# A change to a kernel

A Trainium2 kernel in raw Bass. Each change is traced through the code before it is run; then its result is given, and at the end why.

## The inputs

From the reference program:

~~~python
D_MODEL = 1024
BATCH = 1
SEQ = 256
DEPTH = 1
ATT_HEADS = 8
ATT_KV_HEADS = 2
ATT_HEAD_DIM = 64
ATT_GROUP = ATT_HEADS // ATT_KV_HEADS
WINDOW = 128
ATT_BLOCK = 128
RET_HEADS = 4
RET_KEY_DIM = 128
RET_VAL_DIM = 256
RET_CHUNK = 128
D_FF = -(-8 * D_MODEL // (3 * 256)) * 256
EPS = 1e-6
ATT_Q_W = ATT_HEADS * ATT_HEAD_DIM
ATT_KV_W = ATT_KV_HEADS * ATT_HEAD_DIM
RET_QK_W = RET_HEADS * RET_KEY_DIM
RET_V_W = RET_HEADS * RET_VAL_DIM
IN_WIDTHS = (ATT_Q_W, ATT_KV_W, ATT_KV_W, RET_QK_W, RET_QK_W, RET_V_W, RET_V_W, D_MODEL, D_MODEL)
D_IN = sum(IN_WIDTHS)
CHUNK = 64
MIX_A_WIDTH = D_MODEL // 2
MIX_B_WIDTH = D_MODEL - MIX_A_WIDTH
A_GROUPS = 8
A_GROUP_DIM = MIX_A_WIDTH // A_GROUPS
A_BLOCK = 128
B_HEADS = 8
B_HEAD_DIM = MIX_B_WIDTH // B_HEADS
B_LEFT_CHUNKS = 8
B_BAND = (B_LEFT_CHUNKS + 1) * CHUNK
REL_CLIP = 128
PEER_HEADS = 8
PEER_NKEYS = 128
PEER_EXPERTS = PEER_NKEYS * PEER_NKEYS
PEER_QDIM = 256
PEER_HALF = PEER_QDIM // 2
PEER_TOPK = 16
def setup_inputs(seed=0):
    out = dict(first_inputs(seed))
    for name, value in second_inputs(seed + 1).items():
        if name != "x":
            out[name + "_2"] = value
    return out
def setup_inputs(seed=0):
    import zlib
    import numpy as np
    out = dict(_drawn_inputs(seed))
    spreads = {}
    factors = {'norm_mix': 3.041,
     'att_sinks': 9.862,
     'ret_gn_gain': 6.869,
     'norm_ffn': 3.694,
     'ln_mix_g_2': 3.991,
     'gmlp_norm_g_2': 20.04,
     'q_norm_g_2': 8.0,
     'k_norm_g_2': 8.0,
     'rel_bias_2': 22.477,
     'ln_ffn_g_2': 64.0,
     'gmlp_b_s_2': 3.485}
    for name, (base, spread) in spreads.items():
        noise = np.random.default_rng([zlib.crc32(name.encode()), seed]).standard_normal(out[name].shape)
        drawn = base * np.exp(spread * noise) if base else spread * noise
        out[name] = __import__('jax').numpy.asarray(drawn.astype(out[name].dtype))
    for name, factor in factors.items():
        out[name] = (out[name] * factor).astype(out[name].dtype)
    return out
~~~

## The kernel

This version passes the check below. Parts that the changes do not touch are left out, as marked.

~~~python
import math
from contextlib import ExitStack
import concourse.bass as bass
from concourse import mybir
def two_block_kernel(
    nc, x, x_t, w_in, att_sinks, w_att_o, w_ret_o, w_out, norm_ffn, w_gate, w_up, w_down,
    final_norm, seam_cols, w_in_2, gmlp_norm_g_2, gmlp_ws_t, rel_bias_2,
    w_out_2, ln_ffn_g_2, peer_w_query_2, peer_keys_t, peer_uv, out,
):
    f32, f32r, u32 = mybir.dt.float32, mybir.dt.float32r, mybir.dt.uint32
    ALU, ACT, AX = mybir.AluOpType, mybir.ActivationFunctionType, mybir.AxisListType
    ds = bass.ds
    P = 128
    S, D = x.shape[1], x.shape[2]
    TB = S // P
    KD = D // P
# ... lines 17 to 27 left out
    CHUNK = 512
# ... lines 29 to 38 left out
    def numbered(*groups):
        at, first = 0, {}
        for name, count in groups:
            first[name] = at
            at += count
# ... lines 44 to 50 stand in the diff
    SPLIT = numbered(("att", 2), ("ret", 4), ("merged", 4), ("norm2", 4), ("ff", 11), ("norm3", 4))
    MM = numbered(("s_att", 6), ("ret_s", 4), ("o_att", 2), ("ret_state", 2), ("ret_o", 4),
                  ("s_band", 6), ("o_band_0", 1), ("gate", 2), ("first_s", 1), ("o_band_1", 1), ("second_s", 1),
                  ("s_1_0", 1), ("s_2_0", 1), ("s_3_0", 1), ("s_1_1", 1), ("s_0_1", 1), ("s_2_1", 1), ("s_3_1", 1))
    RS = numbered(("norm1", 1), ("ret", 1), ("norm2", 2), ("final", 2), ("band", 1), ("gate", 1), ("norm4", 2))
    NORM = numbered(("norm2", 1), ("norm3", 1), ("norm4", 1))
# ... lines 57 to 65 stand in the diff
    FIRST_HEADS, LAST_HEADS = (0, 1, 4, 5), (2, 3, 6, 7)
    PROBS_AT = {(b, h0 + h): 4 * n + h * (b + 1) for n, (b, h0, hn) in enumerate(SCORE_JOBS) for h in range(hn)}
    G_RET, G_BS, G_Q, G_K, G_MIX, G_COLS = 0, 8, 16, 17, 18, 32
    SC_MIX, SC_AQ, SC_FFN, SC_FINAL, SC_IN2, SC_PEER, SC_COLS = 0, 2, 4, 6, 8, 10, 12
    SCALES = numbered(("norm1", 1), ("norm2", 2), ("final", 1), ("norm4", 2))
# ... lines 71 to 76 left out
    with ctx:
        def sb(name, shape, dt=f32):
            return ctx.enter_context(nc.sbuf_tensor(name, shape, dt))
        def sem(name):
            return ctx.enter_context(nc.semaphore(name))
        RAW, BIG, ARENA = 4 * 2048, TB * IN1 + 512, 12288
        AT_RAW = 0
        AT_BIG = AT_RAW + RAW
        AT_ARENA = AT_BIG + BIG
        AT_SPARE = AT_ARENA + ARENA
        AT_LATE = AT_SPARE + 2 * D
        AT_W = AT_LATE + 4096
        AT_EXTRA = AT_W + 8192
        AT_X = AT_EXTRA + CHUNK
        AT_HT = AT_X + TB * D
        SLAB = AT_HT + 2 * KD * S
        slab_at = nc.sbuf_base + (-nc.sbuf_base) % 32
        ctx.enter_context(nc.sbuf_tensor("slab", [P, SLAB], f32))
        def at(name, offset, shape, dt=f32):
            return nc.alloc_sbuf_tensor_at(name, shape, dt, offset=slab_at + 4 * offset)
        x_sb = at("x_sb", AT_X, [P, TB, D])
        hT = [at("hT_hi", AT_HT, [P, KD, S], f32r), at("hT_lo", AT_HT + KD * S, [P, KD, S], f32r)]
        mix_whole, norm_whole = at("mix_whole", AT_HT, [P, KD, S]), at("norm_whole", AT_HT + KD * S, [P, KD, S])
        gains_xT = sb("gains_xT", [P, G_COLS + TB * D])
        gains = gains_xT[:, 0:G_COLS]
        xn = gains_xT[:, G_COLS:G_COLS + TB * D].rearrange("p (b d) -> p b d", b=TB)
# ... lines 103 to 105 left out
        left_raw, right_raw = at("left_raw", AT_LATE, [P, 4, 2, CHUNK]), at("right_raw", AT_RAW + 4096, [P, 4, 2, CHUNK])
# ... lines 107 to 117 left out
        peer_row = at("peer_row", AT_BIG + 10240, [P, D])
# ... lines 119 to 127 left out
        ret_s = xn[:, 0, :].rearrange("p (h c i) -> p h c i", h=RH, c=TB)
        state = xn[:, 1, :].rearrange("p (h v) -> p h v", h=RH)
# ... lines 130 to 139 left out
        scales = sb("scales", [P, SC_COLS])
# ... lines 141 to 189 left out
        gemm = [ctx.enter_context(nc.psum_tensor(f"gemm{i}", [P, CHUNK], f32)) for i in range(4)]
        trb = [ctx.enter_context(nc.psum_tensor(f"trb{i}", [P, CHUNK], f32)) for i in range(2)]
# ... lines 192 to 203 left out
        left_landed, right_landed = [sem(f"left_landed{h}") for h in range(2)], [sem(f"right_landed{h}") for h in range(2)]
        query_landed = [[sem(f"query_landed{n}_{q}") for q in range(4)] for n in range(4)]
        left_filled, right_filled, query_filled = sem("left_filled"), sem("right_filled"), sem("query_filled")
        w_used = sem("w_used")
        g_filled = [sem("g_filled0"), sem("g_filled1")]
        g_free = [sem(f"g_free{i}") for i in range(4)]
        tr_hi = sem("tr_hi")
        tr_filled = sem("tr_filled")
        tr_out = [sem("tr_out0"), sem("tr_out1")]
# ... lines 213 to 216 left out
        normed = sem("normed")
# ... lines 218 to 267 left out
        def _(sp):
            def load_x(b):
                sp.dma_start(x_sb[:, b, :], x[0, b * P:(b + 1) * P, :]).then_inc(x_landed[b], 16)
            def load_xt(piece, k, n):
                cols = slice(G_COLS + k * S if k else 0, G_COLS + (k + n) * S)
                sp.dma_start(gains_xT[:, cols], x_t[:, cols]).then_inc(xt_landed[piece], 16)
# ... lines 274 to 343 left out
            sp.wait_ge(tr_filled, TR["qk_band"] + 4)
            for q in (0, 1):
                load_query(1, q)
            sp.wait_ge(tr_filled, TR["p_0"] + 2)
# ... lines 348 to 358 left out
            sp.dma_start(out[0, 0:P, :], xn[:, 0, :]).then_inc(stored, 16)
            for n in (1, 0):
# ... lines 361 to 364 left out
                sp.dma_start(out[0, P:2 * P, n * CHUNK:(n + 1) * CHUNK], xn[:, 1, n * CHUNK:(n + 1) * CHUNK]).then_inc(stored, 16)
            sp.wait_ge(stored, 16 * 3)
        @block.gpsimd
        def _(pool):
# ... lines 369 to 391 left out
            pool.wait_ge(tr_filled, TR["merged"] + 4)
# ... lines 393 to 408 left out
            for k in range(TOPK):
# ... lines 410 to 419 left out
                if k == 4:
                    pool.wait_ge(tr_filled, TR["p_1b"] + 2)
# ... lines 422 to 425 left out
                if k == 7:
                    pool.wait_ge(left_filled, TB)
# ... lines 428 to 448 left out
        def _(act):
            nc.scalar.preload_act_table(ACT.Sqrt)
            def hi(prev, par, landed_at, n=1024, quarters=range(4)):
                for q in quarters:
# ... lines 453 to 458 left out
                    nc.scalar.activation(w_split[0][:, q, 0:n], raw[:, par, q // 2, (q % 2) * n:(q % 2 + 1) * n], ACT.Copy).then_inc(hi_ready, 1)
            def hi_at(c, **kw):
                hi(c - 1, c % 2, landed(c), **kw)
            def squares(b, half, spill=None):
                cols = slice(half * CHUNK, (half + 1) * CHUNK)
                nc.scalar.activation(junk[:, 4 + 2 * b + half, :] if spill is None else spill, x_sb[:, b, cols], ACT.Square, scale=D ** -0.5,
                                     accum_out=ss[:, 2 * b + half:2 * b + half + 1]).then_inc(squared, 1)
            def scale_of(at):
                return lambda b: scales[:, at + b:at + b + 1]
# ... lines 468 to 477 left out
            def tile_out(c, par, b, dst, func=ACT.Copy, scale=1.0, width=CHUNK):
                act.wait_ge(g_filled[b], c + 1)
                nc.scalar.activation(dst, gemm[2 * par + b][:, 0:width], func, scale=scale).then_inc(g_free[2 * par + b], 1)
            def pairs_out(c, par, dst, scale):
                for b in range(TB):
                    act.wait_ge(g_filled[b], c + 1)
                    nc.scalar.activation(dst(b).rearrange("p (i g d) -> p g i d", i=PAIRS, g=2),
                                         gemm[2 * par + b][:].rearrange("p (g i d) -> p g i d", g=2, i=PAIRS), ACT.Copy,
                                         scale=scale(b)).then_inc(g_free[2 * par + b], 1)
            def chunk_out(c, par, dst, func=ACT.Copy, scale=1.0, width=CHUNK):
# ... lines 488 to 494 left out
            def tr_out_copy(n, dst, rows=P, scale=1.0, tiles=4):
                act.wait_ge(tr_filled, n + 1)
                nc.scalar.activation(dst, trb[n % 2][0:rows, :].rearrange("p (k t) -> p k t", k=tiles), ACT.Copy, scale=scale).then_inc(tr_out[n % 2], 1)
            def mm_out_copy(n, dst):
                act.wait_ge(mm_filled, n + 1)
                nc.scalar.activation(dst, mmb[n % 2][:], ACT.Copy).then_inc(mm_out[n % 2], 1)
            def hi_columns(name, jobs=range(4), dst=hT[0], gain=None):
                for n in jobs:
                    half, b = job_of(name, n)
                    t = TR[name] + n
                    act.wait_ge(tr_filled, t + 1)
                    if gain is None:
                        nc.scalar.activation(dst[:, 4 * half:4 * half + 4, b * P:(b + 1) * P],
                                             trb[t % 2][:].rearrange("p (k t) -> p k t", k=4), ACT.Copy).then_inc(tr_hi, 1)
                    else:
                        for k in range(4):
                            ins = nc.scalar.activation(dst[:, 4 * half + k, b * P:(b + 1) * P], trb[t % 2][:, k * P:(k + 1) * P], ACT.Copy,
                                                       scale=gains[:, gain + 4 * half + k:gain + 4 * half + k + 1])
                        ins.then_inc(tr_hi, 1)
            def values_whole(b):
                m = MM[f"o_band_{b}"]
                act.wait_ge(g_filled[b], C_U + 1)
                act.wait_ge(mm_filled, m + 1)
                nc.scalar.activation(mix_whole[:, 4:8, b * P:(b + 1) * P], mmb[m % 2][:].rearrange("p (k t) -> p k t", k=4), ACT.Copy).then_inc(mm_out[m % 2], 1)
            def mixed_whole(b):
# ... lines 520 to 525 stand in the diff
                act.wait_ge(squared, SQUARES["norm4"] + 2 * b + half)
                squares(b, half, late_junk[:])
            def norm_behind(name, c):
# ... lines 529 to 538 left out
            for q in range(4):
                if q < 3:
                    act.wait_ge(xt_landed[q], 16)
                for k in (2 * q, 2 * q + 1):
                    nc.scalar.activation(hT[0][:, k, :], xT[:, k, :], ACT.Copy, scale=gains[:, G_MIX + k:G_MIX + k + 1]).then_inc(xt_hi, 1)
                for k in (2 * q, 2 * q + 1):
                    act.wait_ge(first_landed[k], 16)
                    nc.scalar.activation(first_part_of(w_split[0], k), first_raw(k), ACT.Copy).then_inc(first_k_hi, 1)
# ... lines 547 to 590 left out
            for b in range(TB):
# ... lines 592 to 594 left out
                nc.scalar.activation(attT[0][:, :, b * P:(b + 1) * P], mmb[m % 2][:].rearrange("p (k t) -> p k t", k=4), ACT.Copy).then_inc(tr_hi, 1)
# ... lines 596 to 624 left out
            def ff_gate(c, par):
                for b in range(TB):
                    act.wait_ge(g_filled[b], c + 1)
                    nc.scalar.activation(ff_silu[:, par, b, :], gemm[2 * par + b][:, 0:256], ACT.Silu,
                                         scale=scales[:, SC_FFN + b:SC_FFN + b + 1]).then_inc(ff_silu_ready, 1)
            def ff_hi(f, par):
                p = (TR["ff"] + par) % 2
                act.wait_ge(tr_filled, f + (TR["ff"] + 1))
                nc.scalar.activation(ffT[0][:, ds(f * 2, 2), :].rearrange("p k t -> p (k t)"), trb[p][:], ACT.Copy).then_inc(tr_hi, 1)
# ... lines 634 to 656 left out
            for q in range(4):
                if q % 2 == 0:
                    act.wait_ge(w_landed[last % 2][q // 2], landed(last))
                nc.scalar.activation(w_split[0][:, q, CHUNK:2 * CHUNK], raw[:, last % 2, q // 2, (q % 2) * CHUNK:(q % 2 + 1) * CHUNK], ACT.Copy).then_inc(hi_ready, 1)
            def in2_hi(n, **kw):
                hi_at(C_IN2 + n, **kw)
            def squares_of(b, half, at, ready, count):
                act.wait_ge(ready, count)
# ... lines 665 to 689 left out
            def in2_out(n, func=ACT.Copy):
# ... lines 691 to 693 left out
            def key_columns(b):
                tr_out_copy(TR["qk_band"] + 2 * b + 1, kT2[:, :, b * P:(b + 1) * P], scale=gains[:, G_K:G_K + 1])
# ... lines 696 to 710 left out
            for b in range(TB):
                act.wait_ge(g_free[b], (C_IN2 + 2) // 2 + 1)
                nc.scalar.activation(xn[:, b, 0:HALF], proj2[:, b, HALF:D], ACT.Square, accum_out=ss[:, b:b + 1]).then_inc(squared, 1)
# ... lines 714 to 724 left out
            def gmlp_u(b):
                tile_out(C_IN2 + 4, 0, b, proj2[:, b, 0:HALF], ACT.Gelu_apprx_tanh, scale=scales[:, SC_IN2 + b:SC_IN2 + b + 1])
# ... lines 727 to 730 left out
            nc.scalar.preload_act_table(ACT.Gelu_apprx_tanh)
            gmlp_u(0)
            mixed_whole(0)
# ... lines 734 to 741 stand in the diff
            def half_query_out(filled, cols):
                act.wait_ge(query_filled, filled)
                nc.scalar.activation(first_row[:], gemm[2][:, cols], ACT.Copy, scale=query_scale(0)).then_inc(g_free[2], 1)
            def half_query_columns(name):
                t = TR[name]
                act.wait_ge(tr_filled, t + 1)
                nc.scalar.activation(first_t[:], trb[t % 2][:, 0:2 * P].rearrange("p (k t) -> p k t", k=2), ACT.Copy).then_inc(tr_out[t % 2], 1)
            def second_scores():
                m = MM["second_s"]
                act.wait_ge(mm_filled, m + 1)
                nc.scalar.activation(tk_work[:], mmb[m % 2][:, 0:2 * P], ACT.Copy).then_inc(mm_out[m % 2], 1)
            def queries_out(n, b):
                scaled("norm4", b + 1)
                act.wait_ge(query_filled, QUERY_FILLED[n, b])
                bank = QUERY_BANK[n, b][0]
                nc.scalar.activation(qp[:, b, :], gemm[bank][:], ACT.Copy, scale=query_scale(b)).then_inc(g_free[bank], 1)
# ... lines 758 to 765 left out
            scaled("norm4", 1)
            half_query_out(1, FIRST_COLS)
            half_query_columns("first_q")
# ... lines 769 to 779 left out
            def weigh(n, par, scaled_rows=True, exp_next=True, after={}):
                act.wait_ge(soft_ready, n + 1)
                for k in range(TOPK):
# ... lines 783 to 788 left out
                    nc.scalar.activation(wgt[par][:, k:k + 1], hid_g[par][:, k:k + 1], ACT.Copy, scale=g_soft[par][:, k:k + 1]).then_inc(wgt_done, 1)
                    act.wait_ge(wgt_done, n * TOPK + (k + 1))
                    nc.scalar.activation(diag[k % RING][:], ident[:], ACT.Copy, scale=wgt[par][:, k:k + 1]).then_inc(diag_ready, 1)
# ... lines 792 to 801 left out
            def whole(half):
                return lambda: normed_whole(half, 1)
            weigh(0, 0, scaled_rows=False, after={3: squared_half(0), 6: whole(0), 9: taken(1, 0), 11: turned(1, 0), 14: scored(1, 0)})
            weigh(1, 1, scaled_rows=False, after={5: squared_half(1), 8: whole(1), 11: taken(2, 0), 13: lambda: root_of("norm4", 1), 14: turned(2, 0)})
# ... lines 806 to 815 left out
            nc.scalar.activation(xn[:, 1, 0:CHUNK], gemm[1][:], ACT.Copy).then_inc(left_out, 1)
        @block.vector
        def _(dve):
# ... lines 819 to 828 left out
            def lo_columns(name, jobs=range(4), gain=None):
                for n in jobs:
# ... lines 831 to 833 left out
                    if gain is None:
                        V.tensor_tensor(hT[1][:, 4 * half:4 * half + 4, b * P:(b + 1) * P], trb[t % 2][:].rearrange("p (k t) -> p k t", k=4),
                                        hT[0][:, 4 * half:4 * half + 4, b * P:(b + 1) * P].bitcast(f32), ALU.subtract).then_inc(tr_out[t % 2], 1)
                    else:
# ... lines 838 to 842 left out
                        ins.then_inc(tr_out[t % 2], 1)
            def copy_out_tr(n, dst, src):
                dve.wait_ge(tr_filled, n + 1)
                V.tensor_copy(dst, src).then_inc(tr_out[n % 2], 1)
# ... lines 847 to 864 left out
            def variance(name, b):
                dve.wait_ge(squared, SQUARES[name] + (4 if b else 2 if name == "norm4" else 3))
                V.tensor_scalar(var[:, b:b + 1], ss[:, 2 * b:2 * b + 1], ss[:, 2 * b + 1:2 * b + 2], EPS, ALU.add, ALU.add).then_inc(var_ready, 1)
            def gained(b, half, row):
                cols = slice(half * CHUNK, (half + 1) * CHUNK)
                V.tensor_tensor(xn[:, b, cols], x_sb[:, b, cols], row[:, cols], ALU.mult).then_inc(normed, 1)
# ... lines 871 to 883 left out
            V.tensor_scalar(scales[:, SC_AQ:SC_AQ + TB], scales[:, SC_MIX:SC_MIX + TB], HD_SCALE, None, ALU.mult).then_inc(scale_ready, 1)
# ... lines 885 to 988 left out
            V.tensor_scalar(var[:, 0:TB * RH], mv[:, :, 1], EPS, None, ALU.add).then_inc(var_ready, 1)
# ... lines 990 to 1010 left out
            for n in range(2):
                if n == 1:
                    lo_at(14)
                for b in range(TB):
# ... lines 1015 to 1017 left out
                    V.tensor_tensor(ga, gemm[2 * n + b][:], ga, ALU.mult).then_inc(g_free[2 * n + b], 1)
            for n in range(2):
                lo_at(15 + n)
                for b in range(TB):
                    dve.wait_ge(g_filled[b], C_RET + n + 1)
                    gr = proj[:, b, GR + n * CHUNK:GR + (n + 1) * CHUNK]
                    V.tensor_tensor(gr, gemm[2 * n + b][:], gr, ALU.mult).then_inc(g_free[2 * n + b], 1)
                for b in range(TB):
                    dve.wait_ge(g_free[2 * n + b], (C_RET + n) // 2 + 1)
                    ga = proj[:, b, GA + n * CHUNK:GA + (n + 1) * CHUNK]
                    V.tensor_tensor(ga, ga, proj[:, b, GR + n * CHUNK:GR + (n + 1) * CHUNK], ALU.add).then_inc(merged_ready, 1)
# ... lines 1029 to 1067 left out
            def ff_lo(f, par):
                p = (TR["ff"] + par) % 2
                dve.wait_ge(tr_hi, f + (SPLIT["ff"] + 1))
                V.tensor_tensor(ffT[1][:, ds(f * 2, 2), :].rearrange("p k t -> p (k t)"), trb[p][:],
                                ffT[0][:, ds(f * 2, 2), :].rearrange("p k t -> p (k t)").bitcast(f32), ALU.subtract).then_inc(tr_out[p], 1)
# ... lines 1073 to 1101 left out
            def down_in(b, halves=range(2)):
                dve.wait_ge(g_filled[b], C_IN2)
                for n in halves:
                    xs = x_sb[:, b, n * CHUNK:(n + 1) * CHUNK]
                    V.tensor_tensor(xs, gemm[2 * n + b][:], xs, ALU.add).then_inc(g_free[2 * n + b], len([c for c in range(C_DOWN, C_IN2) if c % 2 == n]))
            def times_gain(b):
                dve.wait_ge(tr_filled, TR["norm3"] + 2 * b + 2)
                dve.wait_ge(squared, SQUARES["final"] + 2 * (b + 1))
                for n in range(2):
                    cols = slice(n * CHUNK, (n + 1) * CHUNK)
                    V.tensor_tensor(x_sb[:, b, cols], x_sb[:, b, cols], final_row[:, cols], ALU.mult).then_inc(final_ready, 1)
# ... lines 1113 to 1132 left out
            V.tensor_scalar(v, s2, EPS, None, ALU.add).then_inc(var_ready, 1)
            in2_lo(1, quarters=(3,))
            inverse_root(2, TB, RS["final"] + 1, dst=s2)
            V.tensor_tensor(scales[:, SC_IN2:SC_IN2 + TB], s2, first, ALU.mult).then_inc(scale_ready, 1)
# ... lines 1137 to 1143 left out
            V.tensor_scalar(var[:, 0:32], ss[:, 0:32], 1.0 / HD, EPS, ALU.mult, ALU.add).then_inc(var_ready, 1)
# ... lines 1145 to 1149 left out
            def query_band(b):
                t = TR["qk_band"] + 2 * b
                dve.wait_ge(tr_filled, t + 1)
                V.tensor_scalar(qT[:, :, b * P:(b + 1) * P], trb[t % 2][:].rearrange("p (i t) -> p i t", i=PAIRS),
                                gains[:, G_Q:G_Q + 1], HD_SCALE, ALU.mult, ALU.mult).then_inc(tr_out[t % 2], 1)
            def band_scores(jobs):
                for n in jobs:
# ... lines 1157 to 1159 left out
                    for h in range(hn):
                        ins = V.tensor_tensor_reduce(out=probs_of[b][:, h0 + h, :], in0=mmb[m % 2][:, h * w:(h + 1) * w],
                                                     in1=rel_toep[:, h0 + h, w - 1::-1] if w < 256 else rel_toep[:, h0 + h, ::-1], scale=1.0, scalar=-3.0e38,
                                                     op0=ALU.add, op1=ALU.max, accum_out=mx[:, b, h0 + h:h0 + h + 1])
# ... lines 1164 to 1177 left out
            V.tensor_scalar(var[:, 0:TB], ss[:, 0:TB], 1.0 / HALF, EPS, ALU.mult, ALU.add).then_inc(var_ready, 1)
# ... lines 1179 to 1192 left out
            def gate_out(n):
                m = MM["gate"] + n
                dve.wait_ge(mm_filled, MM["gate"] + 2)
                for b in range(TB):
                    ins = V.tensor_tensor(proj2[:, b, HALF + 4 * n * HD:HALF + 4 * (n + 1) * HD].rearrange("p (g c) -> p g c", g=4),
                                          mmb[m % 2][:].rearrange("p (g b c) -> p g b c", g=4, b=TB)[:, :, b, :],
                                          gains[:, G_BS + 4 * n:G_BS + 4 * n + 4].unsqueeze(2).to_broadcast([P, 4, HD]), ALU.add)
# ... lines 1200 to 1203 left out
            def gated(b):
                for n in range(2):
                    dve.wait_ge(mm_out[(MM["gate"] + n) % 2], (MM["gate"] + n) // 2 + 1)
                dve.wait_ge(g_free[b], (C_IN2 + 4) // 2 + 1)
# ... lines 1208 to 1219 stand in the diff
            band_scores((4, 5))
            in2_lo(4, quarters=(2,))
            band_max(1, 6)
# ... lines 1223 to 1227 left out
            band_probs(1, 0, 2)
            gate_out(0)
            gate_out(1)
# ... lines 1231 to 1237 stand in the diff
            def settled(in_loop):
                me.settle()
                if in_loop:
                    dve.sem_inc(dve_held, 1)
            def selection(n, par, scores=(), in_place=False):
                halves = [slice(a * P, (a + 1) * P) for a in range(2)]
# ... lines 1244 to 1248 left out
                def first_tops():
                    for bank, count in scores:
                        dve.wait_ge(mm_out[bank], count)
# ... lines 1252 to 1260 left out
                def second_numbers():
# ... lines 1262 to 1264 left out
                    me.put(V.tensor_tensor(cand[:].rearrange("p (i j) -> p i j", i=TOPK), tk_top[:, 0, :].unsqueeze(2).to_broadcast([P, TOPK, TOPK]),
                                           tk_top[:, 1, :].unsqueeze(1).to_broadcast([P, TOPK, TOPK]), ALU.add))
# ... lines 1267 to 1283 left out
                def experts():
# ... lines 1285 to 1287 left out
                    me.link(V.tensor_reduce(picked[:], hits[:], axis=AX.X, op=ALU.add))
                    V.scalar_tensor_tensor(out=expert[par][:], in0=picked[:, 0, :], scalar=float(NKEYS), in1=picked[:, 1, :],
                                           op0=ALU.mult, op1=ALU.add).then_inc(expert_ready, 1)
                return (first_tops, first_numbers, lambda: tops(1, tk_rest), second_numbers, first_best, first_places, second_best, second_places, experts)
            def experts_of(par, lo, hi, side=TOPK):
                r, w, c = slice(lo, hi), hi - lo, slice(0, side)
# ... lines 1294 to 1299 left out
                me.link(V.tensor_reduce(picked[:, :, r], both, axis=AX.X, op=ALU.add))
                V.scalar_tensor_tensor(out=expert[par][:, r], in0=picked[:, 0, r], scalar=float(NKEYS), in1=picked[:, 1, r],
                                       op0=ALU.mult, op1=ALU.add).then_inc(expert_ready, 1)
            first_scores = mmb[MM["first_s"] % 2][:, 0:2 * P]
            def both_halves(eight):
                values = tk_rest[:] if eight else first_scores
                halves = [slice(a * P, (a + 1) * P) for a in range(2)]
                cols = slice(8 * eight, 8 * eight + 8)
# ... lines 1308 to 1320 left out
            def first_eight():
                me.settle()
                V.scalar_tensor_tensor(out=expert[0][:, 0:1], in0=tk_ix[:, 0, 0:1], scalar=float(NKEYS), in1=tk_ix[:, 1, 0:1],
                                       op0=ALU.mult, op1=ALU.add).then_inc(expert_ready, 1)
# ... lines 1325 to 1335 left out
                V.scalar_tensor_tensor(out=expert[0][:, 1:2], in0=second[:, 3:4], scalar=second[:, 2:3], in1=second[:, 0:1],
                                       op0=ALU.mult, op1=ALU.add).then_inc(expert_ready, 1)
# ... lines 1338 to 1358 left out
            def dots(n, par, source, rows):
                for k in rows:
                    dve.wait_ge(row_landed[k % RING], n * 32 + 16 * (k // RING + 1))
                    u_row = uv_ring[k % RING][:, 0:D]
                    V.tensor_tensor_reduce(out=u_row, in0=u_row, in1=source, scale=1.0, scalar=0.0, op0=ALU.mult,
                                           op1=ALU.add, accum_out=hid[par][:, k:k + 1]).then_inc(row_dotted, 1)
# ... lines 1365 to 1378 left out
            def first_tile_out():
                dve.wait_ge(row_free, RING + ROWS)
                for n in range(2):
                    cols = slice(n * CHUNK, (n + 1) * CHUNK)
# ... lines 1383 to 1386 left out
            def last_tile_out():
# ... lines 1388 to 1395 left out
                V.scalar_tensor_tensor(out=xn[:, 1, CHUNK:D], **weighed(APART + 1)).then_inc(out_ready, 1)
# ... lines 1397 to 1416 left out
            dve.wait_ge(scale_ready, SCALES["norm4"] + 2)
# ... lines 1418 to 1437 left out
        def _(pe):
            def tr_bank(n):
                if n >= 2:
                    pe.wait_ge(tr_out[n % 2], n // 2)
# ... lines 1442 to 1446 left out
            def tr_ready(n):
                pe.wait_ge(tr_out[n % 2], n // 2 + 1)
            def mm_ready(n):
                pe.wait_ge(mm_out[n % 2], n // 2 + 1)
            def turn(n, sources, rows=P):
                bank = tr_bank(n)
                for i, src in enumerate(sources):
                    last = nc.tensor.transpose(bank[0:rows, i * P:i * P + src.shape[0]], src, ident[0:src.shape[0], 0:src.shape[0]])
                last.then_inc(tr_filled, 1)
            def three(bank, act_k, w, b, first, last):
                cols = slice(b * P, (b + 1) * P)
# ... lines 1458 to 1493 left out
            def norm_columns(name, b):
                def rows(n, half, b):
                    pe.wait_ge(normed, 4 * NORM[name] + n + 1)
# ... lines 1497 to 1626 left out
            def ff_rows_turned(i, par):
# ... lines 1628 to 1630 left out
                pe.wait_ge(tr_out[p], i + (n_ff + par) // 2)
# ... lines 1632 to 1635 left out
                last.then_inc(tr_filled, 1)
# ... lines 1637 to 1663 left out
            for b in range(TB):
                for f, q in [(f, q) for f in (9, 10) for q in range(4)] if b == 0 else [(f, q) for q in range(4) for f in (9, 10)]:
                    k, n = q // 2, q % 2
                    if b == 0:
                        pe.wait_ge(lo_ready, 4 * (C_DOWN + f) + q + 1)
                        if q == 0:
                            tr_ready(n_ff + f)
                    cols = slice((f - 9) * CHUNK, (f - 8) * CHUNK)
                    last = three(gemm[2 * n + b][:], [a[:, 2 * f + k, :] for a in ffT], [w[:, q, cols] for w in w_split], b, False, f == 10 and k == 1)
# ... lines 1673 to 1681 left out
            def turn_band(b, is_k):
# ... lines 1683 to 1685 left out
                turn(TR["qk_band"] + 2 * b + is_k, [proj2[:, b, at + i * P:at + (i + 1) * P] for i in range(PAIRS)])
            def score_band(jobs):
                for n in ((0, 1) if jobs[0] == 0 else (2, 3) if jobs[0] == 2 else ()):
                    tr_ready(TR["qk_band"] + n)
# ... lines 1690 to 1692 left out
            def turn_band_probs(jobs):
                for n in jobs:
                    b, h0, hn = SCORE_JOBS[n]
                    pe.wait_ge(probs_ready, TB + (1, 1, 2, 2, 3, 3)[n])
                    turn(P_BAND[n], [probs_of[b][:, h0 + h, kb * P:(kb + 1) * P] for h in range(hn) for kb in range(b + 1)])
            def band_values(b, pairs=range(PAIRS)):
                if 0 in pairs:
                    for n in ((0, 1), (2, 3, 4, 5))[b]:
                        tr_ready(P_BAND[n])
# ... lines 1702 to 1719 left out
                        last = nc.tensor.matmul(bank[:, g * P:(g + 1) * P], ws_t[:, 4 * n + g, :], proj2[:, :, at:at + HD], start=True, stop=True)
                    last.then_inc(mm_filled, 1)
            def mixed_columns(b):
# ... lines 1723 to 1729 stand in the diff
                    pe.wait_ge(lo_ready, 4 * C_U + q + 1)
                if q == 0:
                    pe.wait_ge(g_free[b], FREED)
                for j in ks:
                    last = three(gemm[b][:], [a[:, 2 * q + j, :] for a in hT], [w[:, q, j * CHUNK:(j + 1) * CHUNK] for w in w_split], b,
                                 q == 0 and j == 0, q == 3 and j == 1)
                if 1 in ks:
                    done(q, b, last)
            def whole_product(bank, columns, w, q, b, first, final):
                for j in range(2):
                    last = nc.tensor.matmul(bank, columns[:, 2 * q + j, b * P:(b + 1) * P], w[:, j, :], start=(q == first and j == 0), stop=(q == final and j == 1))
                return last
            def mixed_ready(q, b):
                if q == 0:
                    tr_ready(TR[f"mixed_0{b}"])
                if q == 2:
                    mm_ready(MM[f"o_band_{b}"])
            def out_part(half, q, b):
                bank, count = RESIDUAL_BANK[b, half]
                if q % 2 == 0:
                    pe.wait_ge((left_landed, right_landed)[half][q // 2], 16)
                if q == 2:
                    pe.wait_ge(g_free[bank], count - 1)
                mixed_ready(q, b)
                last = whole_product(gemm[bank][:], mix_whole, (left_raw, right_raw)[half][:, q], q, b, 2, 1)
                if q == 1:
# ... lines 1756 to 1767 stand in the diff
            def second_part(q):
                last = whole_product(gemm[2][:, SECOND_COLS], norm_whole, query_raw[0][q][:, :, SECOND_COLS], q, 0, 0, 3)
                if q == 3:
                    last.then_inc(query_filled, 1)
            def query_part(n, q, b):
                bank, count = QUERY_BANK[n, b]
                if b == 0:
                    pe.wait_ge(query_landed[n][q], 16)
                if (n, b) == (1, 1) and q % 2 == 0:
                    tr_ready(TR[f"norm4_{q // 2}1"])
                if q == 0:
                    pe.wait_ge(g_free[bank], count)
                last = whole_product(gemm[bank][:], norm_whole, query_raw[n][q], q, b, 0, 3)
                if q == 3:
                    last.then_inc(query_filled, 1)
            def turn_half_query(name, freed):
                pe.wait_ge(g_free[2], freed)
                turn(TR[name], [first_row[:, i * P:(i + 1) * P] for i in range(2)])
            def score_half_query(name, score, first_key):
                tr_ready(TR[name])
# ... lines 1788 to 1791 left out
            def turn_query(n, b):
                bank, count = QUERY_BANK[n, b]
                pe.wait_ge(g_free[bank], count + 1)
                turn(TR[f"q_{n}_{b}"], [qp[:, b, i * P:(i + 1) * P] for i in range(4)])
            def score_query(n, b):
                tr_ready(TR[f"q_{n}_{b}"])
# ... lines 1798 to 1802 left out
            u_part(0, 0)
            turn_band_probs((0, 1))
            u_part(1, 0)
            u_part(2, 0)
            band_values(0)
            u_part(3, 0)
            gate()
# ... lines 1810 to 1832 stand in the diff
                second_part(q)
            band_values(1)
            turn_half_query("second_q", FREED + 3)
            mixed_columns(1)
            score_half_query("second_q", "second_s", 2)
            for q in (2, 3, 0, 1):
                out_part(0, q, 1)
            def add_rows(b, i, begin=False, end=False, after={}, first=0, rows=TOPK, at=0):
                for k in range(first, first + rows):
# ... lines 1842 to 1845 left out
                    for n in range(1 if last_head and k >= APART else 2):
                        last_row = (APART - 1 if n else TOPK - 1) if last_head else TOPK - 1
                        last = nc.tensor.matmul(gemm[b + 2 * n][:], diag[k % RING][:], uv_ring[k % RING][:, D + n * CHUNK:D + (n + 1) * CHUNK],
# ... lines 1849 to 1854 left out
            def right(q):
                return lambda: out_part(1, q, 1)
            def columns_of(half):
                return lambda: norm4_columns(half, 1)
            def turned(n, b):
                return lambda: turn_query(n, b)
            def scored(n, b):
                return lambda: score_query(n, b)
            pe.wait_ge(g_free[0], FREED + 2)
            pe.wait_ge(g_free[2], FREED + 3)
            add_rows(0, 0, begin=True, after={1: part(1, 0, 0), 3: part(1, 1, 0), 4: columns_of(0), 5: part(1, 2, 0), 7: part(1, 3, 0), 9: right(2),
                                              10: turned(1, 0), 12: scored(1, 0), 13: right(3), 15: right(0)})
            add_rows(0, 1, after={1: right(1), 3: part(2, 0, 0), 5: part(2, 1, 0), 6: columns_of(1), 7: part(2, 2, 0), 9: part(2, 3, 0),
                                  12: turned(2, 0), 14: scored(2, 0)})
            add_rows(0, 2, after={0: part(3, 0, 0), 2: part(3, 1, 0), 4: part(3, 2, 0), 6: part(3, 3, 0), 9: turned(3, 0), 11: scored(3, 0),
# ... lines 1870 to 1872 left out
            add_rows(0, 4, after={2: turned(0, 1), 4: scored(0, 1), 6: part(2, 0, 1), 8: part(2, 1, 1), 10: part(2, 2, 1), 12: part(2, 3, 1), 15: turned(2, 1)})
            add_rows(0, 5, after={1: scored(2, 1), 3: part(3, 0, 1), 5: part(3, 1, 1), 7: part(3, 2, 1), 9: part(3, 3, 1), 12: turned(3, 1), 14: scored(3, 1)})
            with pe.Fori(0, 3) as i:
# ... lines 1876 to 1882 stand in the diff
                add_rows(1, i, rows=RING, at=RING)
            add_rows(1, 0, end=True, first=RING, rows=RING, at=ROWS - RING)
NAMES = ["x", "x_t", "w_in", "att_sinks", "w_att_o", "w_ret_o", "w_out", "norm_ffn", "w_gate", "w_up", "w_down",
# ... lines 1886 to 1911 left out
~~~

## The check

Each version is built for the chip and then run in the instruction-level simulator with its race detector on. The run must end, and the outputs must be finite and agree with the reference within bounds. A version can fail by a data race, a semaphore race, a deadlock, NaN or inf, wrong values, a read of memory that it has not written, or a refusal by the build. The simulator fills memory that was never written with NaN and refuses most reads of bytes that still belong to an earlier tile.

## Change 1, to the kernel above

~~~diff
--- before.py
+++ after.py
@@ -44,7 +44,7 @@
         return first
     TR = numbered(("q_att", 2), ("k_att", 1), ("ret_qk", 4), ("p_att", 6),
                   ("ret", 4), ("merged", 4), ("norm2", 4), ("ff", 11), ("norm3", 4),
-                  ("qk_band", 4), ("p_0", 2), ("mixed_00", 1), ("norm4_00", 1), ("norm4_10", 1), ("first_q", 1),
+                  ("qk_band", 4), ("p_0", 2), ("mixed_00", 1), ("norm4_00", 1), ("norm4_10", 2), ("first_q", 1),
                   ("p_1a", 2), ("p_1b", 2), ("second_q", 1), ("mixed_01", 1), ("norm4_01", 1), ("q_1_0", 1), ("norm4_11", 1),
                   ("q_2_0", 1), ("q_3_0", 1), ("q_1_1", 1), ("q_0_1", 1), ("q_2_1", 1), ("q_3_1", 1))
     P_BAND = [TR["p_0"], TR["p_0"] + 1, TR["p_1a"], TR["p_1a"] + 1, TR["p_1b"], TR["p_1b"] + 1]
@@ -57,9 +57,9 @@
     HEAD_Q = CHUNK // 2
     C_U = C_IN2 + 4
     FREED = (C_IN2 + 3) // 2 + 1
-    RESIDUAL_BANK = {(0, 0): (2, FREED + 1), (0, 1): (0, FREED + 2), (1, 0): (3, FREED + 1), (1, 1): (3, FREED + 2)}
-    QUERY_BANK = {(1, 0): (1, FREED + 1), (2, 0): (1, FREED + 2), (3, 0): (3, FREED + 2), (1, 1): (1, FREED + 3), (0, 1): (3, FREED + 3),
-                  (2, 1): (1, FREED + 4), (3, 1): (3, FREED + 4)}
+    RESIDUAL_BANK = {(0, 0): (2, FREED + 1), (0, 1): (3, FREED + 1), (1, 0): (3, FREED + 2), (1, 1): (3, FREED + 3)}
+    QUERY_BANK = {(1, 0): (1, FREED + 1), (2, 0): (1, FREED + 2), (3, 0): (3, FREED + 3), (1, 1): (1, FREED + 3), (0, 1): (3, FREED + 4),
+                  (2, 1): (1, FREED + 4), (3, 1): (3, FREED + 5)}
     QUERY_FILLED = {job: n + 3 for n, job in enumerate(QUERY_BANK)}
     SCORE_JOBS = [(0, 0, 4), (0, 4, 4), (1, 0, 2), (1, 4, 2), (1, 2, 2), (1, 6, 2)]
     PAIRS = HEADS // 2
@@ -520,6 +520,11 @@
                 tr_out_copy(TR[f"mixed_0{b}"], mix_whole[:, 0:4, b * P:(b + 1) * P])
             def normed_whole(half, b):
                 tr_out_copy(TR[f"norm4_{half}{b}"], norm_whole[:, 4 * half:4 * half + 4, b * P:(b + 1) * P])
+            def right_piece_whole(piece):
+                t = TR["norm4_10"] + piece
+                act.wait_ge(tr_filled, t + 1)
+                nc.scalar.activation(norm_whole[:, 4 + 2 * piece:6 + 2 * piece, 0:P], trb[t % 2][:, 0:2 * P].rearrange("p (k t) -> p k t", k=2),
+                                     ACT.Copy).then_inc(tr_out[t % 2], 1)
             def late_squares(b, half):
                 bank, count = RESIDUAL_BANK[b, half]
                 act.wait_ge(g_free[bank], count)
@@ -734,8 +739,9 @@
             nc.scalar.preload_act_table(ACT.Sqrt)
             late_squares(0, 0)
             normed_whole(0, 0)
+            right_piece_whole(0)
             late_squares(0, 1)
-            normed_whole(1, 0)
+            right_piece_whole(1)
             root_of("norm4", 0)
             def query_scale(b):
                 return scales[:, SC_PEER + b:SC_PEER + b + 1]
@@ -1208,12 +1214,20 @@
                 V.tensor_tensor(proj2[:, b, 0:HALF], proj2[:, b, 0:HALF], proj2[:, b, HALF:D], ALU.mult).then_inc(gated_ready, 1)
             def out2_row(b, half):
                 bank, count = RESIDUAL_BANK[b, half]
-                dve.wait_ge((left_filled, right_filled)[half], b + 1)
+                dve.wait_ge((left_filled, right_filled)[half], b + 1 + half)
                 xs = x_sb[:, b, half * CHUNK:(half + 1) * CHUNK]
                 V.scalar_tensor_tensor(out=xs, in0=xs, scalar=scales[:, SC_FINAL + b:SC_FINAL + b + 1], in1=gemm[bank][:],
                                        op0=ALU.mult, op1=ALU.add).then_inc(g_free[bank], 1)
                 dve.wait_ge(g_free[bank], count)
                 gained(b, half, peer_row)
+            def right_pieces():
+                for piece, bank in enumerate((0, 3)):
+                    dve.wait_ge(right_filled, piece + 1)
+                    cols = slice(CHUNK + piece * HEAD_Q, CHUNK + (piece + 1) * HEAD_Q)
+                    V.scalar_tensor_tensor(out=x_sb[:, 0, cols], in0=x_sb[:, 0, cols], scalar=scales[:, SC_FINAL:SC_FINAL + 1],
+                                           in1=gemm[bank][:, 0:HEAD_Q], op0=ALU.mult, op1=ALU.add).then_inc(g_free[bank], 1)
+                    dve.wait_ge(g_free[bank], FREED + 2 - piece)
+                    V.tensor_tensor(xn[:, 0, cols], x_sb[:, 0, cols], peer_row[:, cols], ALU.mult).then_inc(normed, 1)
             def peer_scale(b):
                 inverse_root(b, 1, RS["norm4"] + b, dst=scales[:, SC_PEER + b:SC_PEER + b + 1], done=scale_ready)
             band_probs(0)
@@ -1231,7 +1245,7 @@
             gated(0)
             band_probs(1, 1, 2)
             out2_row(0, 0)
-            out2_row(0, 1)
+            right_pieces()
             variance("norm4", 0)
             peer_scale(0)
             dve.sem_inc(row_free, RING)
@@ -1723,7 +1737,7 @@
                 pe.wait_ge(gated_ready, b + 1)
                 turn(TR[f"mixed_0{b}"], [proj2[:, b, i * P:(i + 1) * P] for i in range(4)])
             def norm4_columns(half, b):
-                pe.wait_ge(normed, 4 * (NORM["norm4"] - 1) + 2 * b + half + 1)
+                pe.wait_ge(normed, 4 * (NORM["norm4"] - 1) + 3 * b + half + 1)
                 turn(TR[f"norm4_{half}{b}"], [xn[:, b, half * CHUNK + i * P:half * CHUNK + (i + 1) * P] for i in range(4)])
             def u_part(q, b, ks=(0, 1)):
                 if b == 0:
@@ -1756,12 +1770,28 @@
                     last.then_inc((left_filled, right_filled)[half], 1)
                 if b == 1 and half == 0 and q == 3:
                     last.then_inc(left_half, 1)
+            def right_piece(piece, quarters):
+                cols = slice(piece * HEAD_Q, (piece + 1) * HEAD_Q)
+                for q in quarters:
+                    if piece == 0 and q % 2 == 0:
+                        pe.wait_ge(right_landed[q // 2], 16)
+                    if q == 2:
+                        pe.wait_ge(g_free[3 * piece], FREED + 1 - piece)
+                    mixed_ready(q, 0)
+                    last = whole_product(gemm[3 * piece][:, 0:HEAD_Q], mix_whole, right_raw[:, q, :, cols], q, 0, 2, 1)
+                if q == 1:
+                    last.then_inc(right_filled, 1)
+            def right_piece_columns(piece):
+                pe.wait_ge(normed, 4 * (NORM["norm4"] - 1) + 2 + piece)
+                turn(TR["norm4_10"] + piece, [xn[:, 0, CHUNK + piece * HEAD_Q + i * P:CHUNK + piece * HEAD_Q + (i + 1) * P] for i in range(2)])
             def first_part(q):
                 pe.wait_ge(query_landed[0][q], 16)
                 if q == 0:
                     pe.wait_ge(g_free[2], FREED + 1)
-                if q % 2 == 0:
-                    tr_ready(TR[f"norm4_{q // 2}0"])
+                if q == 0:
+                    tr_ready(TR["norm4_00"])
+                if q >= 2:
+                    tr_ready(TR["norm4_10"] + q - 2)
                 last = whole_product(gemm[2][:, FIRST_COLS], norm_whole, query_raw[0][q][:, :, FIRST_COLS], q, 0, 0, 3)
                 if q == 3:
                     last.then_inc(query_filled, 1)
@@ -1810,23 +1840,23 @@
             for q in (2, 3):
                 out_part(0, q, 0)
             mixed_columns(0)
-            for q in (2, 3):
-                out_part(1, q, 0)
+            right_piece(0, (2, 3))
             for q in (0, 1):
                 out_part(0, q, 0)
-            out_part(1, 0, 0)
+            right_piece(0, (0, 1))
             norm4_columns(0, 0)
-            out_part(1, 1, 0)
-            u_part(0, 1)
-            norm4_columns(1, 0)
-            for q in range(4):
+            right_piece(1, (2, 3, 0, 1))
+            right_piece_columns(0)
+            first_part(0)
+            right_piece_columns(1)
+            for q in range(1, 4):
                 first_part(q)
-            u_part(1, 1, (0,))
+            u_part(0, 1, (0,))
             turn_half_query("first_q", FREED + 2)
-            u_part(1, 1, (1,))
+            u_part(0, 1, (1,))
             pe.wait_ge(keys_landed, 16)
             score_half_query("first_q", "first_s", 0)
-            for q in (2, 3):
+            for q in range(1, 4):
                 u_part(q, 1)
             turn_band_probs((2, 3, 4, 5))
             for q in range(4):
@@ -1876,7 +1906,7 @@
                 add_rows(0, i, rows=RING, at=6 * TOPK)
             add_rows(0, 0, end=True, first=RING, rows=RING, at=(PEER_HEADS - 1) * TOPK + RING)
             for bank in (1, 3):
-                pe.wait_ge(g_free[bank], FREED + 5)
+                pe.wait_ge(g_free[bank], FREED + 5 + bank // 3)
             nc.tensor.matmul(gemm[1][:], ident[:], x_sb[:, 1, 0:CHUNK], start=True, stop=False)
             add_rows(1, 0, begin=True, rows=RING)
             with pe.Fori(0, 2 * PEER_HEADS - 2) as i:
~~~

### Trace

1. The hunks, in order.
 - `TR`: `norm4_10` grows from one turn to two, so every later turn moves up by one.
 - Bank tables: residual (0,1) is now (3, FREED+1), and later bank 3 counts rise by one.
 - ACT: new `right_piece_whole(piece)` copies 256 columns of `trb` to `norm_whole` and increments `tr_out`.
 - ACT order: piece 0, `late_squares(0, 1)`, piece 1.
 - DVE: `out2_row` waits for `b + 1 + half`. New `right_pieces` uses `gemm[0]`, `gemm[3]`, `x_sb`, `xn`, `normed`.
 - DVE call: `right_pieces()` replaces `out2_row(0, 1)`.
 - PE: the `normed` count becomes `3 * b`. New `right_piece` and `right_piece_columns`; waits move in `first_part`.
 - PE order: the u parts of tile 1 come later, and `first_part(0)` comes between the two turns.
 - Last hunk: bank 3 waits for FREED+6.

2. Turn numbers. Counting `TR`: qk_band 40-43, p_0 44-45, mixed_00 46, norm4_00 47, norm4_10 48-49, first_q 50, p_1a 51-52, p_1b 53-54, second_q 55, mixed_01 56, norm4_01 57. PE issues `mixed_columns(0)` 46, `norm4_columns(0, 0)` 47, `right_piece_columns(0)` 48, `(1)` 49, first_q 50, the band probabilities 51-54, second_q 55, mixed_01 56. The order equals the numbering. The parity of everything from first_q on flips; the printed users (`half_query_columns`, `tr_out_copy`, `tr_ready`) take `t % 2` or `n % 2`. The evacuation of turns 51-54 is left out.

3. `trb` slots. Turn 48 waits for `tr_out[0] >= 24`, the copy of 46 by `mixed_whole(0)`. Turn 49 waits for `tr_out[1] >= 24`, the copy of 47. Turn 50 waits for `tr_out[0] >= 25`, the copy of 48. Each piece increments `tr_out[t % 2]` exactly once, so the counts hold and no PE write meets an ACT read of the same bank.

4. Bank counts. C_IN2 is even (chunk C_IN2+4 uses par 0), so after four chunks each bank stands at FREED.
 - Bank 0: `gmlp_u(0)` gives FREED+1. Piece 0 waits for `FREED + 1 - 0`, and DVE raises it to FREED+2. `add_rows` waits for FREED+2.
 - Bank 3: piece 1 waits for FREED and DVE raises it to FREED+1. Residual (1,0) waits for FREED+1 and ends at +2; (1,1) waits +2, ends +3; query (3,0) waits +3, ends +4; (0,1) ends +5; (3,1) ends +6. The final wait is `FREED + 5 + 3 // 3` = FREED+6.
 - Bank 1: `gmlp_u(1)` +1, then four queries to +5; its final wait is +5.
 - Bank 2 keeps FREED+1, +2, +3.
 No count is short or unreachable.

5. `right_filled`. Piece 0 makes it 1, piece 1 makes it 2, `out_part(1, q, 1)` at q = 1 makes it 3. DVE waits 1, 2 and, for (1,1), `1 + 1 + 1` = 3. For half 0 the count stays `b + 1`. Could another reader of `right_filled` still expect TB as the total? The printed pool wait is on `left_filled`; parts of the SP and pool streams are left out, so nothing is shown to fail.

6. `normed`. norm2 gives 4. `gained(0, 0)` makes 5, the pieces 6 and 7, tile 1 8 and 9. `norm4_columns(0, 0)` waits for 4+0+0+1 = 5; the pieces wait for 4+2+0 = 6 and 7; tile 1 waits for 4+3+0+1 = 8 and 9. All match.

7. Can the new PE order stall? PE reaches `norm4_columns(0, 0)` after issuing the left product and piece 0, so DVE can finish `out2_row(0, 0)`. `right_piece(1, ...)` waits on bank 3 and on `mixed_ready`, both already available. `right_piece_columns(0)` needs `normed` 6, which needs only `right_filled` 1. `first_part(0)` needs the copy of 47, which ACT makes after `late_squares(0, 0)`, released by `g_free[2]` at FREED+1. `right_piece_columns(1)` needs `normed` 7, whose product is already issued. ACT then meets turn 48, `late_squares(0, 1)` on `g_free[3] >= FREED + 1`, and turn 49. Every wait points at something earlier in the other streams, so no cycle appears. Whether `query_landed[0]` depends on `done(0, 1, ...)` lies in lines left out.

8. Does `late_squares(0, 1)` see both pieces? It reads all of `x_sb[:, 0, 512:1024]` after bank 3's count. DVE waits for `g_free[0] >= FREED + 2` before issuing piece 1, and that increment is on piece 0's write. Reaching FREED+1 on bank 3 therefore covers both. The Trainium skill's VectorE page says a same-engine read after write needs a semaphore; each piece's multiply has its own `g_free` wait between, FREED+2 and FREED+1, so that also closes.

9. `first_part` reads. q = 0 and 1 read `norm_whole` rows 0-3, copied by `normed_whole(0, 0)` under `tr_ready(47)`. q = 2 reads rows 4-5, written by piece 0, under `tr_ready(48)`, `tr_out[0] >= 25`. q = 3 reads rows 6-7 under `tr_ready(49)`, `tr_out[1] >= 25`. `4 + 2 * piece:6 + 2 * piece` gives exactly those rows. Later queries of tile 0 follow these waits on PE.

10. Does writing `norm_whole` spoil `hT[1]` for the delayed tile 1 u parts? They share bytes, but the copies write columns 0:P and `three(..., b=1)` reads P:2P. Tile 0's u product ends before turn 48 on PE, and the TensorE page states that matmuls complete in program order. No overlap.

11. Accumulation. Each piece starts at q = 2, j = 0 and stops at q = 1, j = 1, alone in its bank and 256 columns wide. Between piece 0's halves PE writes `gemm[2]`, another bank. `u_part(0, 1, (0,))` starts bank 1 (start needs q == 0 and j == 0), then `(1,)` adds j = 1, then `range(1, 4)` ends with stop at q = 3, j = 1; the transposes between go to `trb`. By the PSUM page the bits cleared by a first matmul belong to its own bank, so no group loses its sum. `done` is called for q = 0, 1, 2, 3 in order, once each.

12. Operands. `right_raw[:, q, :, cols]` is [P, 2, 256] and `w[:, j, :]` is [P, 256], matching `gemm[...][:, 0:HEAD_Q]`. Both chunks of `right_raw` have been waited for by piece 0 before piece 1. The DVE update has one PSUM tensor input, which is legal. The columns 512:768 and 768:1024 of `x_sb`, `peer_row` and `xn` tile the right half. The piece transposes read those two ranges of `xn`.

13. Weighing. Banks, counts, turn parity, order and data all close on printed lines. The riskiest new access is `late_squares(0, 1)` reading both pieces behind one bank's count; `dve.wait_ge(g_free[bank], FREED + 2 - piece)` closes it. What remains is unseen users of `right_filled`, `normed` or turn parity. The forecast is a pass.

Verdict before the run: it passes the check (chance of passing: 86 in 100).

### Result

The version passed the check. It also gave the right result on a Trainium2 chip.

## Why change 1 passed

A near version failed with a data race:

~~~text
PsumBankConflict: PSUM bank conflict (core 0): DVE READ(gemm0) and the earlier PE WRITE(gemm0) both use PSUM bank 0, partitions 0-31, and nothing orders them: the earlier instruction is PE instruction #2145 and engine DVE is only synchronized with PE instructions through #2133.
Prior Instruction I-6566 :  PE Matmult out=[dt.float32@gemm0_set+256:[[512, 128], [1, 256]]] in=[dt.float32@right_raw_57_set+1792:[[4096, 128], [1, 256]], dt.float32@mix_whole_52_set+768:[[2048, 128], [1, 128]]] start_tensor_calc=False stop_tensor_calc=True tile_size=(128, 128) tile_position=(0, 0)  update:S[right_filled]++1
[cut]
~~~

From that version to this one (the hunks that bear on the fault; 3 others are left out):

~~~diff
--- before.py
+++ after.py
@@ -58,7 +58,7 @@
     C_U = C_IN2 + 4
     FREED = (C_IN2 + 3) // 2 + 1
-    RESIDUAL_BANK = {(0, 0): (2, FREED + 1), (0, 1): (0, FREED + 3), (1, 0): (3, FREED + 1), (1, 1): (3, FREED + 2)}
-    QUERY_BANK = {(1, 0): (1, FREED + 1), (2, 0): (1, FREED + 2), (3, 0): (3, FREED + 2), (1, 1): (1, FREED + 3), (0, 1): (3, FREED + 3),
-                  (2, 1): (1, FREED + 4), (3, 1): (3, FREED + 4)}
+    RESIDUAL_BANK = {(0, 0): (2, FREED + 1), (0, 1): (3, FREED + 1), (1, 0): (3, FREED + 2), (1, 1): (3, FREED + 3)}
+    QUERY_BANK = {(1, 0): (1, FREED + 1), (2, 0): (1, FREED + 2), (3, 0): (3, FREED + 3), (1, 1): (1, FREED + 3), (0, 1): (3, FREED + 4),
+                  (2, 1): (1, FREED + 4), (3, 1): (3, FREED + 5)}
     QUERY_FILLED = {job: n + 3 for n, job in enumerate(QUERY_BANK)}
     SCORE_JOBS = [(0, 0, 4), (0, 4, 4), (1, 0, 2), (1, 4, 2), (1, 2, 2), (1, 6, 2)]
@@ -1222,10 +1222,10 @@
                 gained(b, half, peer_row)
             def right_pieces():
-                for piece in range(2):
+                for piece, bank in enumerate((0, 3)):
                     dve.wait_ge(right_filled, piece + 1)
                     cols = slice(CHUNK + piece * HEAD_Q, CHUNK + (piece + 1) * HEAD_Q)
                     V.scalar_tensor_tensor(out=x_sb[:, 0, cols], in0=x_sb[:, 0, cols], scalar=scales[:, SC_FINAL:SC_FINAL + 1],
-                                           in1=gemm[0][:, piece * HEAD_Q:(piece + 1) * HEAD_Q], op0=ALU.mult, op1=ALU.add).then_inc(g_free[0], 1)
-                    dve.wait_ge(g_free[0], FREED + 2 + piece)
+                                           in1=gemm[bank][:, 0:HEAD_Q], op0=ALU.mult, op1=ALU.add).then_inc(g_free[bank], 1)
+                    dve.wait_ge(g_free[bank], FREED + 2 - piece)
                     V.tensor_tensor(xn[:, 0, cols], x_sb[:, 0, cols], peer_row[:, cols], ALU.mult).then_inc(normed, 1)
             def peer_scale(b):
@@ -1776,8 +1776,8 @@
                     if piece == 0 and q % 2 == 0:
                         pe.wait_ge(right_landed[q // 2], 16)
-                    if piece == 0 and q == 2:
-                        pe.wait_ge(g_free[0], FREED + 1)
+                    if q == 2:
+                        pe.wait_ge(g_free[3 * piece], FREED + 1 - piece)
                     mixed_ready(q, 0)
-                    last = whole_product(gemm[0][:, cols], mix_whole, right_raw[:, q, :, cols], q, 0, 2, 1)
+                    last = whole_product(gemm[3 * piece][:, 0:HEAD_Q], mix_whole, right_raw[:, q, :, cols], q, 0, 2, 1)
                 if q == 1:
                     last.then_inc(right_filled, 1)
~~~

The riskiest place is DVE reading piece 0 while PE writes piece 1. DVE starts after `dve.wait_ge(right_filled, piece + 1)`, so at 1 it knows only that piece 0 is done. PE, after `norm4_columns(0, 0)`, runs `right_piece(1, (2, 3, 0, 1))` without waiting for that read. What keeps it right is the bank choice: `gemm[3 * piece][:, 0:HEAD_Q]` on PE and `enumerate((0, 3))` on DVE put the pieces in banks 0 and 3.

The near version put both in `gemm[0]`, at different columns, and waited on `g_free[0]` only for piece 0. The message shows this: PE #2145 writes `gemm0_set+256`, reads `right_raw_57_set+1792` (q = 1, j = 1, column 256) and updates `right_filled`, so it is the last matmul of piece 1. DVE is synchronized only through #2133; four transposes and eight matmuls lead from there to #2145, which fits the end of piece 0. The DVE instruction is not printed; it is likely the `V.scalar_tensor_tensor` of piece 0.

The deciding rule is in the message and in the Trainium skill's PSUM page: two engines in one bank and quadrant collide even on disjoint columns, while different banks run clean.

Each bank is still guarded: `pe.wait_ge(g_free[3 * piece], FREED + 1 - piece)` holds piece 0 for FREED+1 and piece 1 for FREED.

The trace in hindsight. The forecast was right. Step 11 decided it with each piece "alone in its bank", and step 4 recounted the waits: bank 0 from FREED+1 to FREED+2, bank 3 from FREED to FREED+1 at piece 1 and up to FREED+6. The trace never asked directly whether DVE's read of piece 0 meets PE's write of piece 1, and step 13 named `late_squares(0, 1)` as riskiest instead. Steps 5, 7 and 13 left doubts on unprinted lines: other users of `right_filled`, `normed` and turn parity, and whether `query_landed[0]` depends on `done`. The pass shows that none of them breaks this version.

To carry over. When one PSUM product is split so that an engine drains the first piece while PE computes the second, check that the pieces lie in different banks, or that PE waits for the drain: disjoint columns of one bank and quadrant are not enough.
